# A change to a kernel

A Trainium2 kernel in raw Bass. Each change is traced through the code before it is run; then its result is given, and at the end why.

## The inputs

From the reference program:

~~~python
D_MODEL = 1024
BATCH = 1
SEQ = 512
DEPTH = 2
DEC_BATCH = 8
DEC_SEQ = 16
PAST_LEN = 512
CHUNK = 64
N_AB = (DEPTH + 1) // 2
N_ATT = DEPTH // 2
D_A = D_MODEL // 2
HEAD_A = 64
H_A = D_A // HEAD_A
DECAY_LORA = 64
AAA_LORA = 64
GATE_LORA = 128
A_COLS = 3 * D_A + DECAY_LORA + AAA_LORA + GATE_LORA
LNX_EPS = 64e-5
D_B = D_MODEL - D_A
GROUP_CH = 16
N_GROUPS = D_B // GROUP_CH
P_STATE = 64
AB_COLS = A_COLS + D_B
HEAD_DIM = 64
N_HEADS = D_MODEL // HEAD_DIM
N_KV = 4
GQ = N_HEADS // N_KV
WINDOW = 128
WIN_CHUNKS = WINDOW // CHUNK
WIN_BUF = min(WINDOW, PAST_LEN)
QKV_COLS = (N_HEADS + 2 * N_KV) * HEAD_DIM
SCALE = HEAD_DIM ** -0.5
D_FF = 4 * D_MODEL
RMS_EPS = 1e-6
kernel_name = 'hybrid_rwkv7_s5_swa_stream_step'
~~~

The reference program's inputs, by name, type and shape:

~~~text
x_prompt: float32 [1, 512, 1024]
x_sample: float32 [8, 16, 1024]
state_rwkv: float32 [1, 8, 8, 64, 64]
state_shift: float32 [1, 8, 1792]
state_ssm_re: float32 [1, 8, 32, 64]
state_ssm_im: float32 [1, 8, 32, 64]
cache_k: float32 [1, 8, 128, 4, 64]
cache_v: float32 [1, 8, 128, 4, 64]
norm_mix: float32 [2, 1024]
norm_ffn: float32 [2, 1024]
ab_w_in: float32 [1, 1024, 2304]
ab_mu: float32 [1, 1792]
rwkv_w0: float32 [1, 512]
rwkv_w2: float32 [1, 64, 512]
rwkv_a0: float32 [1, 512]
rwkv_a2: float32 [1, 64, 512]
rwkv_g2: float32 [1, 128, 512]
rwkv_k_k: float32 [1, 512]
rwkv_k_a: float32 [1, 512]
rwkv_r_k: float32 [1, 8, 64]
rwkv_lnx_w: float32 [1, 512]
rwkv_lnx_b: float32 [1, 512]
s5_lam_re: float32 [1, 32, 64]
s5_lam_im: float32 [1, 32, 64]
s5_log_dt: float32 [1, 32]
s5_b_re: float32 [1, 32, 64, 16]
s5_b_im: float32 [1, 32, 64, 16]
s5_c_re: float32 [1, 32, 16, 64]
s5_c_im: float32 [1, 32, 16, 64]
s5_d: float32 [1, 512]
s5_w_glu: float32 [1, 512, 512]
ab_w_out: float32 [1, 1024, 1024]
att_w_qkv: float32 [1, 1024, 1536]
att_q_norm: float32 [1, 64]
att_k_norm: float32 [1, 64]
att_sinks: float32 [1, 16]
att_w_out: float32 [1, 1024, 1024]
ffn_w1: float32 [2, 1024, 4096]
ffn_w2: float32 [2, 4096, 1024]
~~~

## The kernel

This version passes the check below. Parts that the changes do not touch are left out, as marked.

~~~python
from contextlib import ExitStack
import concourse.bass as bass
from concourse import mybir
F32 = mybir.dt.float32
F32R = mybir.dt.float32r
ALU = mybir.AluOpType
ACT = mybir.ActivationFunctionType
AX = mybir.AxisListType
P = 128
D = 1024
KT = D // P
NP_TOK, NB, ST = 512, 8, 16
T = NP_TOK + NB * ST
HALF = T // 2
NPAIR = 4
# ... lines 16 to 30 left out
GELU_C = 0.7978845608028654
# ... lines 32 to 35 left out
N_IN, N_OUT, N_FF, N_QKV = 9, 4, 4, 6
# ... lines 37 to 52 left out
C_ID, C_ONE, C_BD, C_PS, C_SS = 0, 1, 2, 3, 4
# ... lines 54 to 60 left out
def hybrid_step(nc, xT, w, prm, cst, shift, w2a2, g2, wglu, bc5, h05, s0, ckT, cv, cko, cvo,
                y, o_shift, o_srw, o_prw, o_s5p, o_s5s, o_kv, o_ck, o_cv):
    with ExitStack() as ctx:
        def sb(name, shape, dt=F32, c=ctx):
            return c.enter_context(nc.sbuf_tensor(name, shape, dt))
        PS = ctx.enter_context(nc.psum_tensor("PS", [P, 8, 512], F32))
        X = sb("X", [P, KT, T])
        WR = sb("WR", [P, 2, SLOT])
# ... lines 69 to 75 left out
        KN = sb("KN", [P, 20])
# ... lines 77 to 99 left out
        with ExitStack() as c3:
# ... lines 101 to 112 left out
            Z = sb("Z", [P, A_TILES, ZW], F32, c3)
# ... lines 114 to 129 left out
            with ExitStack() as c5:
# ... lines 131 to 137 left out
                GX = sb("GX", [P, T], F32, c5)[:, :]
# ... lines 139 to 145 left out
            WG = WR[:, 0].rearrange("p (k c) -> p k c", k=4)
            GO = [Z[:, 13, 0:T], GX, Z[:, 4, 0:T], Z[:, 8, 0:T]]
# ... lines 148 to 216 left out
        LS, ARS = O0, [AR2, AR1]
# ... lines 218 to 223 left out
        IDN, ONES, BD = cstt(C_ID), cstt(C_ONE), cstt(C_BD)
# ... lines 225 to 245 left out
        unit_evac = sem("unit_evac")
# ... lines 247 to 263 left out
        glu_done, glu_tanh, glu_out = sem("glu_done"), sem("glu_tanh"), sem("glu_out")
        shift_ready, lowrank_in, s0_in = sem("shift_ready"), sem("lowrank_in"), sem("s0_in")
        srw_stored, prw_stored = sem("srw_stored"), sem("prw_stored")
        ln_inv, ln_spread, ln_scaled = sem("ln_inv"), sem("ln_spread"), sem("ln_scaled")
# ... lines 268 to 270 left out
        kk_inv, kk_spread, b_ready, bk_ready = sem("kk_inv"), sem("kk_spread"), sem("b_ready"), sem("bk_ready")
# ... lines 272 to 274 left out
        bonus_sum, bonus_ready = sem("bonus_sum"), sem("bonus_ready")
# ... lines 276 to 281 left out
        pool_made, gh_done, gh_ready = sem("pool_made"), sem("gh_done"), sem("gh_ready")
        shifted, rate_ready, bo_ready = sem("shifted"), sem("rate_ready"), sem("bo_ready")
        gs_done, gs_ready, se_done, se_ready = sem("gs_done"), sem("gs_ready"), sem("se_done"), sem("se_ready")
        st_done, st_ready = sem("st_done"), sem("st_ready")
        oo_done, o_ready, ln_sum, ln_sq, ln_sd, ab_out = (sem("oo_done"), sem("o_ready"), sem("ln_sum"),
                                                          sem("ln_sq"), sem("ln_sd"), sem("ab_out"))
# ... lines 288 to 298 left out
        AO = N_IN + N_OUT + MLP + N_QKV
# ... lines 300 to 310 left out
        for name, n in [("in", N_IN), ("out", N_OUT)] + mlp_stages[0] + [("qkv", N_QKV), ("ao", N_OUT)] + mlp_stages[1]:
# ... lines 312 to 359 left out
        def group_banks(g, at):
            n = len(GROUPS[g])
            return PS[:, BANK[g]:BANK[g] + 2, at:at + 64 * n].rearrange("p c (i k) -> p i c k", k=64)
        def wa_bank(p, low):
            return 4 if p == 0 else 6
        LN_AT = 272
        def kk_at(p):
            return 0 if p == 0 else 256
# ... lines 368 to 374 stand in the diff
            return [g for g in range(3) if LEVELS[g] > l]
        def lvn(p, l, g):
            return p * LV_PAIR + sum(len(active(m)) for m in range(l)) + active(l).index(g)
        @block.sync
        def _(sp):
            sp.dma_start(PR[:, :], prm).then_inc(params_in, 16)
            sp.dma_start(X[:, 0], xT[:, 0]).then_inc(x_in[0], 16)
            sp.dma_start(WR[:, 0], w[0]).then_inc(w_in[0], 16)
            for k in range(1, KT):
                sp.dma_start(X[:, k], xT[:, k]).then_inc(x_in[k], 16)
            sp.dma_start(CS[:, 0:2 * P], cst[:, 0:2 * P]).then_inc(ones_in, 16)
            sp.dma_start(WR[:, 1], w[1]).then_inc(w_in[1], 16)
            sp.dma_start(CS[:, 2 * P:C_RST], cst[:, 2 * P:C_RST]).then_inc(cst_in, 16)
            def load(i):
                for r in range(2):
                    sp.wait_ge(w_split, 4 * i + (2 * r - 2))
                    sp.dma_start(WR[:, r], w[bass.ds(2 * i + r, 1)].rearrange("a p c -> p (a c)")).then_inc(w_in[r], 16)
            def load_in(n):
                sp.wait_ge(w_split, 2 * n - 2)
                sp.dma_start(WR[:, n % 2], w[n]).then_inc(w_in[n % 2], 16)
            def toeplitz(j5):
                sp.wait_ge(gs5_evac, j5 + 1)
                sp.dma_start(GD[j5], GS5).then_inc(gd_out, 16)
                sp.wait_ge(gd_out, 16 * (j5 + 1))
                if j5 > 0:
                    sp.wait_ge(y5_done, j5)
                rows = GD[j5].rearrange("(g c) x -> c g x", c=16)
                for n in range(L5):
                    sp.dma_start(TOE[16 * (7 - n):16 * (8 - n), :, 16 * n:P], rows[:, :, 0:P - 16 * n]).then_inc(toe_in, 16)
# ... lines 404 to 415 left out
            sp.wait_ge(w_split, 2 * N_IN)
            sp.dma_start(WG, wglu).then_inc(glu_w_in, 16)
            for a in range(4):
                sp.wait_ge(g_out, a + 1)
                sp.dma_start(YD[a], UC[:, a].rearrange("p g c -> p (g c)")).then_inc(gd_out, 16)
                sp.wait_ge(gd_out, 16 * (a + 5))
            for a in range(4):
                rows = YD[a].rearrange("(t c) (g n) -> g c t n", c=16, g=8)
                for g in range(8):
                    sp.dma_start(UF[16 * g:16 * g + 16, a], rows[g]).then_inc(y_relayout[a], 16)
            for k in range(KT):
                if k != 4:
                    sp.dma_start(X[:, k], xT[:, k]).then_inc(x_in[k], 16)
            sp.wait_ge(glu_done, 8)
            sp.wait_ge(cs_ready, NPAIR)
            sp.dma_start(X[:, 4], xT[:, 4]).then_inc(x_in[4], 16)
            sp.dma_start(WR[:, 0], w[N_IN + 1]).then_inc(w_in[0], 16)
            sp.wait_ge(w_split, 2 * N_IN + 2)
            sp.dma_start(WR[:, 1], w[N_IN + 2]).then_inc(w_in[1], 16)
            with sp.Fori((N_IN + 3) // 2, SLOTS // 2) as i:
                load(i)
            if SLOTS % 2:
                sp.wait_ge(w_split, 2 * (SLOTS - 2))
                sp.dma_start(WR[:, 0], w[SLOTS - 1]).then_inc(w_in[0], 16)
        @block.gpsimd
        def _(pool):
# ... lines 442 to 489 left out
            def mix(tile, dst):
# ... lines 491 to 494 left out
                o(gt(dst, dst, prm_col("mu", tile).broadcast_to((P, T)), M))
                gt(dst[:, 0:NP_TOK], dst[:, 0:NP_TOK], Z[:, tile, 1:1 + NP_TOK], A)
                return gt(ds_, ds_, zp[:, :, 1:1 + ST], A)
            def masked(a, src):
                four = (P, 4, 2, 64)
                return gt(TM3[:, a].rearrange("p b (h k) -> p b h k", h=2), src.unsqueeze(1).broadcast_to(four),
                          ROWM.unsqueeze(2).unsqueeze(3).broadcast_to(four), M).then_inc(pool_made, 1)
            def rwkv():
                pool.wait_ge(mixed, 3)
                mix(0, RKV[:, 0]).then_inc(r_mixed, 1)
                pool.wait_ge(unit_done, 2 * N_IN)
                nc.gpsimd.memset(SG[:, 0], 0.0).then_inc(pool_made, 1)
                pool.dma_start(WX[:, :], w[N_IN]).then_inc(wh_in[N_IN % 2], 16)
# ... lines 508 to 528 left out
            for i in (N_IN + 1, N_IN + 2):
                if i == N_IN + 2:
                    pool.wait_ge(ab_out, NPAIR - 1)
# ... lines 532 to 539 left out
        def _(pe):
# ... lines 541 to 553 left out
            def slot_as_ready(name, xh, xl, kt, wait, order, L=None):
# ... lines 555 to 561 left out
                if s0 > 0:
                    pe.wait_ge(unit_evac, 2 * s0 - (2 if name in ("qkv", "up00") else 0))
# ... lines 564 to 584 left out
            def slot(name, i, u, xh, xl, kt, first=None, between=None):
# ... lines 586 to 590 left out
                for j in range(2):
                    bank = first[j] if first else 2 * j
                    if name == "in" and i == 2:
                        pe.wait_ge(unit_evac, j + 1)
                    elif bank < 4:
                        pe.wait_ge(unit_evac, 2 * i + (2 * s0 + j - 1))
# ... lines 597 to 658 left out
            def glu(j, h, ks=range(4)):
                if j == 0 and h == 0:
                    pe.wait_ge(glu_w_in, 16)
                    pe.wait_ge(b_ready, 2)
                if j == 0 and h == 0:
                    for k in range(4):
                        pe.wait_ge(y_relayout[k], 16 * 8)
                if h == 1:
                    pe.wait_ge(glu_tanh, 2 * j + 1)
                for k in ks:
                    last = mm(PS[:, 7, 0:HALF], WG[:, k, j * P:(j + 1) * P],
                              UF[:, k, 4 * h:4 * h + 4, :].rearrange("p t c -> p (t c)"), start=(k == 0), stop=(k == 3))
                if ks[-1] == 3:
                    last.then_inc(glu_done, 1)
            def halves(bank, a, x):
                for h in range(2):
                    last = mm(PS[:, bank + h, 0:HALF], a, x[:, h * HALF:(h + 1) * HALF], start=True, stop=True)
                return last
# ... lines 677 to 727 left out
            def ln_squares(p):
                pe.wait_ge(ln_sq, p + 1)
                for t in range(5):
                    last = mm(PS[:, 5, LN_AT + 2 * t:LN_AT + 2 * t + 2], LO(p)[:, t * P:(t + 1) * P], BD[:, 0:P:64],
                              start=True, stop=True)
                last.then_inc(ln_sum, 1)
            def ln_back(p):
                pe.wait_ge(ln_inv, p + 1)
                pe.wait_ge(*((b_ready, p + 3) if p + 2 < NPAIR else (ln_sq, p + 1)))
                for t in range(5):
                    last = mm(PS[:, ln_bank(p) + t // 4, (t % 4) * P:(t % 4 + 1) * P], LS[:, t * P:(t + 1) * P], IDN,
# ... lines 739 to 742 left out
                pe.wait_ge(lowrank_in, 32)
                halves(ln_bank(p), G2[:, p * P:(p + 1) * P], TL[:, 1]).then_inc(ln_sum, 1)
# ... lines 745 to 755 stand in the diff
                return slice(64 * x, 64 * x + 64)
            def chain(p, c):
# ... lines 758 to 762 left out
                last.then_inc(st_done, 1)
            def outputs(p):
                pe.wait_ge(st_ready, (p + 1) * NCH)
                pe.wait_ge(se_ready, p + 1)
                if p + 1 < NPAIR:
                    pe.wait_ge(glu_tanh, 2 * p + 4)
                for c in range(NCH):
                    for hh in range(2):
                        mm(PS[half(hh), 6 + c // 5, (c % 5) * CH:(c % 5 + 1) * CH], SG[half(hh), c],
                           RT(p)[half(hh), c * CH:(c + 1) * CH], start=True, stop=True)
                for s in range(NB):
# ... lines 774 to 867 left out
            def tile_gh(p, g):
                pe.wait_ge(au_ready, 3 * p + g + 2)
                reads(p, g)
                for i, t in enumerate(GROUPS[g]):
# ... lines 872 to 878 left out
                    for c, hh in QUADS:
                        last = mm(PS[half(hh), BANK[g] + c, ah:ah + 64], TOK[half(c), t, 1, half(hh)], TOK[half(c), t, 2, half(hh)],
# ... lines 881 to 887 stand in the diff
                        mm(PS[half(hh), 6 + c, 64 * t:64 * t + 64], AU[half(c), t, hh, 1], GM[half(c), br:br + 64],
                           start=True, stop=False)
# ... lines 890 to 923 left out
            def front(p):
                pe.wait_ge(bk_ready, 2 * (p + 1))
                pe.wait_ge(feat_ready, p + 1)
                if p > 0:
                    pe.wait_ge(gh_ready, 2 * p)
                    pe.wait_ge(gs_ready, 2 * p)
                def step(c):
                    if p > 0:
# ... lines 932 to 963 stand in the diff
                first_level(p, 1)
                first_level(p, 2)
                values_in(p)
            def middle(p):
                nxt, prev = p + 1 < NPAIR, p > 0
                level_x(p, 0)
                level_t(p, 0)
                if prev:
# ... lines 972 to 974 left out
                if nxt:
# ... lines 976 to 978 left out
                if nxt:
                    wa(p + 1, 1)
                tile_au(p, 2)
                if prev:
                    ln_squares(p - 1)
                if nxt:
# ... lines 985 to 989 left out
                if nxt:
                    kk_back(p + 1)
                level_t(p, 4)
            def end(p):
                nxt, prev = p + 1 < NPAIR, p > 0
                tile_au(p, 0)
                if prev:
# ... lines 997 to 999 left out
                if prev:
                    gate(p - 1)
                else:
                    glu(0, 0)
                    glu(0, 1)
                tile_gh(p, 1)
                sample_h(p)
                if nxt:
                    bonus(p + 1)
                outputs_in(p)
                sample_end(p)
            def rwkv():
                kk(0)
                kk_back(0)
                bonus(0)
# ... lines 1015 to 1037 left out
            def out_products(q):
                r = (N_IN + q) % 2
                wh, wl = [x.rearrange("p (k c) -> p k c", k=4) for x in ((WX[:, :], WY[:, :]) if q == 0 else (WH[:, r], WL[:, r]))]
                xh, xl = (XH5, XL5) if q < 2 else (XHB, XLB)
                pe.wait_ge(w_split, 2 * (N_IN + q + 1))
                pe.wait_ge(xn_lo, KT + (4 if q < 2 else 8))
                for j in range(4):
                    bank, n = (2 * (j % 2) if q < 3 else 2 * j), 4 * q + j
                    if n < 2:
                        pe.wait_ge(gh_ready, 2 * NPAIR)
                    elif n < 10:
                        pe.wait_ge(part_evac, n - 1)
                    elif n < 14:
                        pe.wait_ge(unit_evac, 2 * N_IN + n - 9)
                    else:
                        pe.wait_ge(ab_out, NPAIR)
# ... lines 1054 to 1072 left out
            def value_rows(lo, hi):
                pe.wait_ge(unit_evac, unit0("qkv") + 4)
# ... lines 1075 to 1100 left out
            def scores(i):
                kv, t = i // KV_UNITS, i % KV_UNITS
                if i == 0:
                    pe.wait_ge(vw_ready, NCH + NB)
                    pe.wait_ge(kv_ready, 2)
                elif i == UNITS - 1:
                    pe.wait_ge(sm_exp, i)
                elif i > 1:
                    pe.wait_ge(sm_exp, i - 1)
                bank = score_bank(i)
                if t < 4:
                    pe.wait_ge(unit_evac, unit0("qkv") + 2 * kv + 6)
                    for c in range(2):
                        n = 2 * t + c
                        for g in range(4):
                            half, t2 = g % 2, g // 2
                            r = slice(64 * half, 64 * half + 64)
                            q = Q[r, 2 * kv + t2, n * CH:(n + 1) * CH]
                            if n == 0:
                                last = mm(PS[0:64, bank + half, t2 * P + 64:t2 * P + P], q, KD[r, kv, 0:CH],
                                          start=True, stop=True)
                            else:
                                last = mm(PS[64 * c:64 * c + 64, bank + half, t2 * P:(t2 + 1) * P], q,
                                          KD[r, kv, (n - 1) * CH:(n + 1) * CH], start=True, stop=True)
                else:
                    pe.wait_ge(qs_ready, kv + 1)
                    pe.wait_ge(ks_ready, kv + 1)
                    pe.wait_ge(ks_in, 16 * max(kv + 1, 2))
                    for b in range(NB):
                        for half in range(2):
                            r = slice(64 * half, 64 * half + 64)
                            last = mm(PS[32 * (b % 4):32 * (b % 4) + 32, bank + half, (b // 4) * KEYS:(b // 4 + 1) * KEYS],
                                      QS[r, kv, b], KS(kv)[r, b], start=True, stop=True)
                last.then_inc(sc_done, 1)
# ... lines 1135 to 1142 left out
            def values(i):
                kv, t = i // KV_UNITS, i % KV_UNITS
                pe.wait_ge(pt_ready, i + 1)
                if i >= 1:
                    pe.wait_ge(o_lo, i)
                if t < 4:
                    for c in range(2):
                        for half in range(2):
                            out = PS[64 * half:64 * half + 64, 7, 0:256].rearrange("p (a c q) -> p a c q", a=2, c=2)
                            g = 4 * (i % 2) + 2 * half
                            last = mm(out[:, :, c], VW[:, 2 * t + c, kv * 64:kv * 64 + 64],
                                      PT[:, g:g + 2, c * 64:c * 64 + 64], start=True, stop=True)
                else:
                    pe.wait_ge(cache_in, 16)
                    for b in range(NB):
                        for half in range(2):
                            out = PS[64 * half:64 * half + 64, 7, 0:256].rearrange("p (a b q) -> p a b q", a=2, b=NB)
                            last = mm(out[:, :, b], VS[0:KEYS, b, kv * 64:kv * 64 + 64],
                                      PT[0:KEYS, 4 * (i % 2) + 2 * half + b // 4, 32 * (b % 4):32 * (b % 4) + 32],
# ... lines 1162 to 1172 stand in the diff
                if n not in GAPS:
                    return
# ... lines 1175 to 1179 left out
            def query_slot(p):
# ... lines 1181 to 1184 left out
                for j in range(2):
                    wc = slice(j * P, (j + 1) * P)
                    for h in range(2):
                        if j == 0 and h == 0:
                            if p == 0:
                                pe.wait_ge(unit_evac, u0 + 5)
# ... lines 1191 to 1193 left out
                        elif j == 0:
                            pe.wait_ge(unit_evac, u0 + 2 * i)
# ... lines 1196 to 1198 left out
                        else:
                            pe.wait_ge(unit_evac, u0 + 2 * i + 1)
# ... lines 1201 to 1208 left out
            def ao_part(j, ks, hs=(0, 1)):
# ... lines 1210 to 1213 left out
                for k in ks:
# ... lines 1215 to 1222 left out
            def qkv_attention():
# ... lines 1224 to 1249 left out
                values(17)
# ... lines 1251 to 1262 left out
            def up_slot(l, g, i, beside_norm=False):
# ... lines 1264 to 1266 left out
                for j in range(2):
                    if i == 0:
                        if j == 0:
                            pe.wait_ge(x_added, added(l, g, -5))
                        else:
                            pe.wait_ge(unit_evac, 16 * g + 2 * (at - 1))
                    elif j == 0 and i == 1:
                        pe.wait_ge(unit_evac, 16 * g + 2 * (at - 1))
# ... lines 1275 to 1349 left out
        def _(act):
# ... lines 1351 to 1354 left out
            def h2(ap):
                return ap.rearrange("p (h t) -> p h t", h=2)
            def norm_high(L, k):
# ... lines 1358 to 1365 left out
                fn(xh[:, k], X[:, k], ACT.Copy, scale=prm_col("g", 8 * L + k)).then_inc(xn_hi, 1)
# ... lines 1367 to 1371 left out
            def norm(L, n):
# ... lines 1373 to 1379 left out
                fn(h2(RSTD), halves(norm_bank(L)), ACT.Sqrt, bias=prm_col("eps"), scale=1.0 / D).then_inc(rms_ready, 1)
            def u_out(a):
                act.wait_ge(unit_evac, a + 3)
# ... lines 1383 to 1391 left out
            def s5_scalars():
# ... lines 1393 to 1396 left out
                fn(S5[:, 9], S5[:, 7], ACT.Sin, bias=prm_col("halfpi"), scale=-1.0).then_inc(s5_fn, 1)
# ... lines 1398 to 1411 left out
            def ends(j5):
# ... lines 1413 to 1416 left out
                fn(RHO[:, :, 1:NCP], S5[:, 10, 4 * j5:4 * j5 + 4].unsqueeze(2).broadcast_to((P, 4, NCP - 1)), ACT.Copy)
# ... lines 1418 to 1420 left out
            def gelu_square(j5):
# ... lines 1422 to 1426 left out
                fn(GQ.rearrange("p i j c -> p i (j c)"), PS[:, 6:8, 0:4 * NC5], ACT.Square, scale=GELU_ROOT).then_inc(g_sq, 1)
            def gelu_tanh(j5):
# ... lines 1429 to 1433 left out
                fn(GT.rearrange("p i j c -> p (i j c)"), GQ.rearrange("p i j c -> p (i j c)"), ACT.Tanh,
                   scale=GELU_C).then_inc(g_tanh, 1)
            def low_ranks():
                act.wait_ge(mixed, 1)
                fn(TL[0:64, 0], TL[0:64, 0], ACT.Tanh).then_inc(lora_act, 1)
                o(fn(TL[:, 1], TL[:, 1], ACT.Tanh, scale=0.5))
                fn(TL[:, 1], TL[:, 1], ACT.Copy, bias=0.5, scale=0.5).then_inc(lora_act, 1)
            def in_stage():
# ... lines 1442 to 1477 left out
                kk_root(0)
                gelu_square(3)
                gelu_tanh(3)
                act.wait_ge(shift_ready, 17)
                act.dma_start(o_shift, ZL[:, :, :]).then_inc(stored, 16)
            def glu(j, h):
                act.wait_ge(glu_done, 2 * j + h + 1)
                fn(GO[j][:, h * HALF:(h + 1) * HALF], PS[:, 7, 0:HALF], ACT.Tanh, scale=0.25).then_inc(glu_tanh, 1)
            def squares(p):
                act.wait_ge(mixed, 2 * p + 2)
                if p == 0:
                    act.wait_ge(stored, 16 * 4)
                else:
                    act.wait_ge(feat_ready, p)
                fn(TP[:, 4], RKV[:, 1], ACT.Square, scale=prm_col("k_k", p)).then_inc(kk_sq, 1)
            def low_rank(p, low):
                act.wait_ge(wa_done, 2 * p + low + 1)
                fn(h2(TP[:, 2 + low]), halves(wa_bank(p, low)), ACT.Tanh, bias=HP[:, 4 * low + p:4 * low + p + 1],
                   scale=0.5).then_inc(wa_act, 1)
            def kk_root(p):
                act.wait_ge(kk_sum, p + 1)
                fn(KN[:, 0:10], PS[:, 5, kk_at(p):kk_at(p) + 10], ACT.Sqrt).then_inc(kk_norm, 1)
            def decays(p):
# ... lines 1501 to 1503 left out
                fn(TP[:, 1], TP[:, 1], ACT.Exp, scale=-1.0).then_inc(decay_exp, 1)
# ... lines 1505 to 1528 left out
            def finish_center(p):
                act.wait_ge(ln_sum, 3 * p + 1)
                fn(h2(LC(p)), halves(ln_bank(p)), ACT.Copy)
                fn(h2(LO(p)), halves(ln_bank(p)), ACT.Square).then_inc(ln_sq, 1)
            def rate_in(p):
                act.wait_ge(wa_act, 2 * p + 1)
                fn(TP[:, 0], TP[:, 2], ACT.Copy, bias=-0.5 * EXPM05, scale=-0.5 * EXPM05).then_inc(rate_ready, 1)
            def bonus_bias(p):
                act.wait_ge(bonus_ready, p + 1)
                fn(BO[p % 3], BO[p % 3], ACT.Identity, bias=prm_col("lnb", p)).then_inc(bo_ready, 1)
            def mix_shift(tile, dst):
                ds_ = dst[:, NP_TOK:T].rearrange("p (b t) -> p b t", b=NB)
                zp = Z[:, tile, 1 + NP_TOK:ZW].rearrange("p (b t) -> p b t", b=NB)
                fn(dst[:, 0:NP_TOK], Z[:, tile, 0:NP_TOK], ACT.Copy, scale=prm_col("mu", tile))
                fn(ds_, zp[:, :, 0:ST], ACT.Copy, scale=prm_col("mu", tile)).then_inc(shifted, 1)
# ... lines 1544 to 1549 left out
            def next_values(p):
                act.wait_ge(tr_done, 5 * p)
                act.wait_ge(bonus_ready, p)
                mix_shift(8 + p, RKV[:, 2])
            def finish_sd(p):
                act.wait_ge(ln_sum, 3 * p + 2)
                fn(KN[:, 10:20], PS[:, 5, LN_AT:LN_AT + 10], ACT.Sqrt, bias=prm_col("eps_ln"), scale=1.0 / 64).then_inc(ln_sd, 1)
# ... lines 1557 to 1559 left out
            def tiles(p):
                nxt, prev = p + 1 < NPAIR, p > 0
                if p == 0:
                    act.wait_ge(y5_done, 4)
                    act.dma_start(G2[:, :], g2).then_inc(lowrank_in, 16)
                for i, t in enumerate(TOK_ORDER):
                    act.wait_ge(tr_done, 5 * p + i + 1)
# ... lines 1567 to 1576 stand in the diff
                    glu(p, 1)
                    state_out(p - 1)
                bonus_bias(p)
                tile_u0(p)
                if prev:
                    act.wait_ge(oo_done, p)
                act.dma_start(S0[:, :, :], s0[p]).then_inc(s0_in, 16)
                level_t(p, 0)
                if nxt:
                    squares(p + 1)
                if prev:
                    finish_center(p - 1)
                if not nxt:
                    ab_high(4)
                level_t(p, 1)
                if nxt:
# ... lines 1593 to 1597 left out
                if nxt:
# ... lines 1599 to 1602 left out
                if nxt:
# ... lines 1604 to 1607 left out
                if prev:
                    finish_sd(p - 1)
                level_t(p, 3)
                level_t(p, 4)
                tile_au(p, 1, 0)
                tile_au(p, 2, 1)
                if not prev:
                    glu(0, 0)
                    glu(0, 1)
                tile_o0(p)
                act.wait_ge(se_ready, p + 1)
                act.dma_start(o_srw[p], SRO[:, :, :]).then_inc(srw_stored, 16)
            def rwkv():
                for p in range(NPAIR):
                    tiles(p)
# ... lines 1623 to 1632 left out
            def ab_high(k):
                if k < 4:
                    act.wait_ge(ab_out, k + 1)
                    fn(XHB[:, k], Z[:, k, 0:T], ACT.Copy).then_inc(xn_hi, 1)
                else:
# ... lines 1638 to 1641 left out
                    fn(prompt_cols(XH5[:, k - 4]), GO5[k - 4][:, :, 0:NCP], ACT.Copy, scale=0.25)
                    for h in range(2):
                        last = fn(sample_cols(XH5[:, k - 4], h), GO5[k - 4][:, :, NCP + h * NB:NCP + (h + 1) * NB], ACT.Copy,
                                  scale=0.25)
# ... lines 1646 to 1651 left out
            def up_even(l, g, i):
                act.wait_ge(unit_evac, 16 * g + (unit0(f"up{l}0") + 2 * i + 1))
# ... lines 1654 to 1658 left out
            def up_odd(l, g, i):
                t0 = UNIT_SUMS[i][1]
                act.wait_ge(unit_evac, 16 * g + (unit0(f"up{l}0") + 2 * i + 2))
                fn(halves(4 * (i % 2) + 2), h2(SC[:, 1]), ACT.Square).then_inc(h_hi, 1)
# ... lines 1663 to 1689 left out
            def square(m):
                u0, t = unit0("qkv"), NORM_TILES[m]
                act.wait_ge(unit_evac, u0 + QKV_TILES.index(t) + 1)
# ... lines 1693 to 1695 left out
            def key_root(m):
                act.wait_ge(qk_sum, m + 1)
                fn(h2(SC[:, 2 + m]), halves(4 + 2 * m), ACT.Sqrt, bias=prm_col("eps"), scale=1.0 / 64).then_inc(qk_rms, 1)
            def query_root(p):
# ... lines 1700 to 1702 left out
                fn(KN[:, :], PS[:, 1, 0:20], ACT.Sqrt, bias=prm_col("eps_q")).then_inc(qk_rms, 1)
# ... lines 1704 to 1710 left out
            def exps(i):
# ... lines 1712 to 1718 left out
                for g in range(4):
                    c = 10 * (g % 2) + 2 * t + g // 2
                    last = fn(ee(i)[:, g * kk:(g + 1) * kk], PS[:, score_bank(i) + g // 2, (g % 2) * kk:(g % 2 + 1) * kk], ACT.Exp,
                              bias=sm[1][:, g:g + 1], scale=RQ[:, kv, c:c + 1] if t < 4 else 1.0, accum_out=sm[4][:, g:g + 1])
# ... lines 1723 to 1731 left out
            def out_high(i):
                act.wait_ge(pv_done, i + 1)
                ps, dst = o_tiles(i, XHB)
                fn(dst, ps, ACT.Copy).then_inc(o_hi, 1)
            def cached_keys(kv):
                act.dma_start(KS(kv)[:, :, 0:CH], ckT[:, kv]).then_inc(ks_in, 16)
            def qkv_attention():
# ... lines 1739 to 1753 left out
                square(3)
                for q in range(UNITS + 1):
# ... lines 1756 to 1767 stand in the diff
                        square(4 + 2 * p)
                    if q == 6:
# ... lines 1770 to 1773 left out
                out_high(17)
                transposed(18)
                out_high(18)
                transposed(19)
                out_high(19)
# ... lines 1779 to 1794 left out
            for k in range(KT):
                act.wait_ge(unit_evac, unit0("dn13") + k + 1)
# ... lines 1797 to 1799 left out
        def _(dve):
# ... lines 1801 to 1804 left out
            def h2(ap):
                return ap.rearrange("p (h t) -> p h t", h=2)
# ... lines 1807 to 1818 left out
            def evac_in(u):
# ... lines 1820 to 1837 left out
                last.then_inc(unit_evac, 1)
# ... lines 1839 to 1966 left out
            def s5_samples(j5):
                pr = slice(4 * j5, 4 * j5 + 4)
                two = (P, 2, 4, NB)
                p8 = [PW[:, ri, pr, L5:L5 + 1].unsqueeze(1).broadcast_to(two) for ri in range(2)]
# ... lines 1971 to 1981 left out
            def s5_states(j5):
# ... lines 1983 to 1985 left out
                e = [ET[:, ri, pr].unsqueeze(1).broadcast_to(both) for ri in range(2)]
# ... lines 1987 to 2034 left out
            def gelu_out(j5):
                dve.wait_ge(g_tanh, j5 + 1)
                stt(UC[:, j5].rearrange("p (i j) c -> p i (j c)", i=2), GT.rearrange("p i j c -> p i (j c)"), 1.0,
                    PS[:, 6:8, 0:4 * NC5], A, M).then_inc(g_out, 1)
            def glu(j):
                dve.wait_ge(glu_tanh, 2 * j + 2)
                stt(GO[j], GO[j], 1.0, UF[:, j].rearrange("p t c -> p (t c)"), A, M).then_inc(glu_out, 1)
            def decay_sums(p):
                T1, T2, T3 = [TP[:, a] for a in range(3)]
                if p > 0:
                    dve.wait_ge(bk_ready, 2 * p)
# ... lines 2046 to 2065 left out
            def kk_inverse(p):
                dve.wait_ge(kk_norm, p + 1)
                o(ts(KN[:, 0:10], KN[:, 0:10], 1e-12, None, ALU.max))
                o(v.reciprocal(KN[:, 0:10], KN[:, 0:10]))
                v.tensor_copy(TP[:, 4].rearrange("p (a c) -> p a c", c=64),
                              KN[:, 0:10].unsqueeze(2).broadcast_to((P, 10, 64))).then_inc(kk_inv, 1)
            def kk_scale(p):
# ... lines 2073 to 2075 left out
                stt(T4, T4, 1.0, T5, A, M).then_inc(b_ready, 1)
            def beta_kappa(p):
                dve.wait_ge(b_ready, p + 1)
# ... lines 2079 to 2091 left out
            def bonus(p):
                dve.wait_ge(bonus_sum, p + 1)
                tt(h2(BO[p % 3]), halves(bonus_bank(p)), h2(RKV[:, 2]), M).then_inc(bonus_ready, 1)
            def finish_1(p):
                dve.wait_ge(oo_done, p + 1)
                dve.wait_ge(o0_ready, p + 1)
                tt(h2(LO(p)), halves(6), h2(O0), A).then_inc(o_ready, 1)
# ... lines 2099 to 2106 stand in the diff
                   M).then_inc(ln_scaled, 1)
                dve.wait_ge(ln_scaled, p + 1)
                dve.wait_ge(bo_ready, p + 1)
                o(stt(LC(p), LC(p), prm_col("lnw", p), BO[p % 3], M, A))
            def finish_5(p):
                dve.wait_ge(ln_sum, 3 * p + 3)
                tt(Z[:, p, 0:T].rearrange("p (h t) -> p h t", h=2), halves(ln_bank(p)), h2(LC(p)), M).then_inc(ab_out, 1)
# ... lines 2114 to 2118 left out
            def in_stage(steps):
# ... lines 2120 to 2187 left out
                dve.wait_ge(unit_evac, 2 * N_IN - 2)
# ... lines 2189 to 2194 left out
                dve.wait_ge(unit_evac, 2 * N_IN)
# ... lines 2196 to 2203 left out
            def tile_gm(p, g):
# ... lines 2205 to 2219 left out
                tt(ba, ba, I64.unsqueeze(1).unsqueeze(1).broadcast_to((P, 2, n, 64)), A).then_inc(gm_ready, 1)
            def tile_first(p, g):
# ... lines 2222 to 2227 left out
                tt(tv[:, 1], PS[:, BANK[g]:BANK[g] + 2, 256:256 + 64 * n].rearrange("p h (i k) -> p i h k", k=64),
                   half_mask(C_U1).unsqueeze(1).unsqueeze(1).broadcast_to(three), M).then_inc(tt_first, 1)
            def level_x(p, l):
                for g in active(l):
                    n = len(GROUPS[g])
                    dve.wait_ge(lx_done, lvn(p, l, g) + 1)
                    tt(XM[:, 256 * g:256 * g + P * n].rearrange("p (i h k) -> p i h k", h=2, k=64),
                       PS[:, BANK[g]:BANK[g] + 2, 0:64 * n].rearrange("p h (i k) -> p i h k", k=64),
                       half_mask(C_LV + 64 * l).unsqueeze(1).unsqueeze(1).broadcast_to((P, n, 2, 64)), M).then_inc(xm_ready, 1)
# ... lines 2237 to 2240 left out
            def tile_gh(p, g):
# ... lines 2242 to 2250 left out
                tt(gg, group_banks(g, 256), I64.unsqueeze(1).unsqueeze(1).broadcast_to(four), A)
                tile_rt(p, g).then_inc(gh_ready, 1)
            def sample_rt(p):
                dve.wait_ge(gs_done, 2 * p + 1)
                tile_rt(p, 2)
                tt(GS[:, 0].rearrange("p (c b) k -> p c b k", c=2), PS[:, 4:6, 256:512].rearrange("p c (b k) -> p c b k", b=4),
                   I64.unsqueeze(1).unsqueeze(1).broadcast_to((P, 2, 4, 64)), A).then_inc(gs_ready, 1)
            def sample_hs(p):
                dve.wait_ge(gs_done, 2 * p + 2)
                four = (P, 2, 4, 64)
                pend = PEND[:, p % 2, NCH:NCH + NB].rearrange("p (c b) -> p c b", c=2).unsqueeze(3).broadcast_to(four)
                tt(GS[:, 1].rearrange("p (c b) k -> p c b k", c=2),
                   PS[:, 4:6, 0:256].rearrange("p c (b k) -> p c b k", b=4), pend, M).then_inc(gs_ready, 1)
            def sample_state(p):
# ... lines 2265 to 2267 left out
                pend = PEND[:, p % 2, NCH:NCH + NB].unsqueeze(2).broadcast_to((P, NB, 64))
# ... lines 2269 to 2289 left out
            def middle(p):
                nxt, prev = p + 1 < NPAIR, p > 0
                level_x(p, 0)
                if nxt:
# ... lines 2294 to 2296 left out
                if prev:
                    glu(p)
                if nxt:
                    mix_in(3 * p + 2, p + 1, RKV[:, 0]).then_inc(r_mixed, 1)
                level_x(p, 2)
                if nxt:
# ... lines 2303 to 2306 left out
                if nxt:
# ... lines 2308 to 2311 left out
                if prev:
# ... lines 2313 to 2315 left out
                if nxt:
# ... lines 2317 to 2321 left out
            def end(p):
                nxt, prev = p + 1 < NPAIR, p > 0
                if prev:
                    dve.wait_ge(prw_stored, 16 * p)
                    finish_4(p - 1)
                if nxt:
                    bonus_terms(p + 1)
                tile_gh(p, 0)
# ... lines 2330 to 2340 stand in the diff
                        dve.wait_ge(y_relayout[a], 16 * 8)
                    glu(0)
# ... lines 2343 to 2364 left out
            def out_add(q, j):
# ... lines 2366 to 2368 left out
                else:
                    dve.wait_ge(unit_done, 2 * (N_IN + q + 1))
                if q < 2:
                    dve.wait_ge(x_in[k], 32)
                tt(h2(X[:, k]), halves(bank), h2(X[:, k]), A).then_inc(part_evac if q < 2 else unit_evac, 1)
# ... lines 2374 to 2386 left out
            def add_tiles(name, L):
                dve.wait_ge(unit_evac, unit0(name))
                for k in range(KT):
                    u = unit0(name) + k
                    dve.wait_ge(unit_done, u + 1)
                    xk = h2(X[:, k])
                    dve.wait_ge(x_in[k], 32 if k == 0 else 48)
                    tt(xk, halves(2 * (k % 2)), xk, A).then_inc(unit_evac, 1)
# ... lines 2395 to 2419 left out
            def up_pair(l, g, i):
# ... lines 2421 to 2424 left out
                def evacuate(j):
                    dve.wait_ge(unit_done, 16 * g + (u + j + 1))
                    stt(h2(SC[:, j]), halves(bank + 2 * j), 0.0, h2(RSTD), ALU.max, M).then_inc(unit_evac, 1)
# ... lines 2428 to 2511 left out
            def query_inv(p):
                dve.wait_ge(qk_rms, p + 3)
                v.reciprocal(RQ[:, p], KN[:, :]).then_inc(qk_inv, 1)
            def spread_in(p):
# ... lines 2516 to 2518 left out
                tt(SPL.rearrange("p (a h c) -> p a h c", a=2, h=2),
                   RQ[:, p].rearrange("p (a t h) -> p a t h", a=2, h=2)[:, :, 4].unsqueeze(3).broadcast_to((P, 2, 2, 64)),
                   prm_cols("qrow").unsqueeze(1).unsqueeze(1).broadcast_to((P, 2, 2, 64)), M).then_inc(qk_inv, 1)
            def qkv_evac(j):
# ... lines 2523 to 2525 left out
                tt(h2(dst), halves(2 * (j % 2)), h2(RSTD), M).then_inc(unit_evac, 1)
            def query_evac(p, j, h):
# ... lines 2528 to 2532 left out
                tt(Q[:, tile, cols], PS[:, h, 0:HALF], RSTD[:, cols], M).then_inc(part_evac if h == 0 else unit_evac, 1)
# ... lines 2534 to 2555 left out
            def unit_views(i):
                kv, kk = i // KV_UNITS, P if i % KV_UNITS < 4 else KEYS
                sink = (SK[:, 4 * kv:4 * kv + 4].rearrange("p (a b) -> p a b", a=2) if kk == P
                        else SK[:, 16 + 2 * kv:18 + 2 * kv].unsqueeze(2).broadcast_to((P, 2, 2)))
# ... lines 2560 to 2578 left out
            def over_sum(i):
# ... lines 2580 to 2583 left out
                tt(e, e, sm[5].unsqueeze(3).broadcast_to(shape), M).then_inc(sm_p, 1)
            def out_low(i):
                dve.wait_ge(o_hi, i + 1)
                ps, dst = o_tiles(i, XLB)
                _, hi = o_tiles(i, XHB)
                tt(dst, ps, hi.bitcast(F32), S_).then_inc(o_lo, 1)
            def qkv_attention():
# ... lines 2591 to 2603 left out
                for q in range(UNITS + 1):
                    p, n = q // KV_UNITS, q % KV_UNITS
                    if n == (4 if p < 3 else 1):
# ... lines 2607 to 2612 stand in the diff
                        query_inv(p)
# ... lines 2614 to 2621 stand in the diff
                        new_keys(2 + q // 16)
                over_sum(UNITS - 1)
                out_low(17)
                out_low(18)
                out_low(19)
# ... lines 2627 to 2655 left out
def constants():
# ... lines 2657 to 2672 left out
    tiles.append(np.broadcast_to(np.where(t < NP_TOK, t % CH, t % ST) != 0, (P, T)))
# ... lines 2674 to 2756 left out
~~~

## The check

Each version is built for the chip and then run in the instruction-level simulator with its race detector on. The run must end, and the outputs must be finite and agree with the reference within bounds. A version can fail by a data race, a semaphore race, a deadlock, NaN or inf, wrong values, a read of memory that it has not written, or a refusal by the build. The simulator fills memory that was never written with NaN and refuses most reads of bytes that still belong to an earlier tile.

## Change 1, to the kernel above

~~~diff
--- before.py
+++ after.py
@@ -368,7 +368,7 @@
         def kk_back_bank(p):
             return 4 if p == 0 else 6
         def bonus_bank(p):
-            return 2 if p == 0 else 6
+            return 2 if p == 0 else 0
         def ln_bank(p):
             return 4 if p == NPAIR - 1 else 6
         def active(l):
@@ -745,11 +745,9 @@
             def bonus(p):
                 pe.wait_ge(bonus_in, p + 1)
                 if p > 0:
-                    pe.wait_ge(b_ready, p + 1)
+                    pe.wait_ge(gh_ready, 2 * p - 1)
                 else:
                     pe.wait_ge(unit_evac, 2 * N_IN)
-                if p > 0:
-                    pe.wait_ge(*((glu_tanh, 2) if p == 1 else (ab_out, p - 1)))
                 halves(bonus_bank(p), BD, BO[p % 3]).then_inc(bonus_sum, 1)
             QUADS = [(c, hh) for c in range(2) for hh in range(2)]
             def half(x):
@@ -881,7 +879,7 @@
                                   start=False, stop=True)
                 last.then_inc(gh_done, 1)
             def outputs_in(p):
-                pe.wait_ge(*((bonus_ready, p + 2) if p + 1 < NPAIR else (ab_out, p)))
+                pe.wait_ge(*((glu_tanh, 2) if p == 0 else (ab_out, p)))
                 for t in range(5):
                     for c, hh in QUADS:
                         br = gm_at(t, hh, 1)
@@ -932,32 +930,33 @@
                         chain(p - 1, c)
                 by_token(p, 0)
                 step(1)
-                if p == 0:
-                    pe.wait_ge(unit_evac, 2 * N_IN - 1)
+                pe.wait_ge(*((unit_evac, 2 * N_IN - 1) if p == 0 else (bonus_ready, p + 1)))
                 gram(p, 0)
                 step(2)
                 if p > 0:
                     pe.wait_ge(se_ready, p)
                 by_token(p, 1)
+                if p > 0:
+                    glu(p, 0, range(0, 2))
                 step(3)
                 if p == 0:
                     pe.wait_ge(bonus_ready, 1)
                 gram(p, 1)
+                if p > 0:
+                    glu(p, 0, range(2, 4))
                 step(4)
                 by_token(p, 2)
-                if p > 0:
-                    glu(p, 0, range(0, 2))
                 step(5)
                 by_token(p, 3)
-                if p > 0:
-                    glu(p, 0, range(2, 4))
                 step(6)
                 by_token(p, 4)
+                if p > 0:
+                    glu(p, 1, range(0, 2))
                 step(7)
+                if p > 0:
+                    glu(p, 1, range(2, 4))
                 pe.wait_ge(tok_ready, 5 * p + 5)
                 gram(p, 2)
-                if p > 0:
-                    glu(p, 1)
                 first_level(p, 0)
                 if p > 0:
                     outputs(p - 1)
@@ -1162,11 +1161,11 @@
                                       start=True, stop=True)
                 last.then_inc(pv_done, 1)
             def attend(i):
-                scores(i)
+                if i >= 3:
+                    values(i - 3)
                 if i >= 2:
                     transposes(i - 2)
-                if i >= 3:
-                    values(i - 3)
+                scores(i)
             def gap(p, n):
                 if n == 90:
                     query_back(p)
@@ -1567,10 +1566,10 @@
                     fn(TOK[:, t, 0:4].rearrange("p a c -> p (a c)"), PS[:, TOK_BANK[i], :], ACT.Copy).then_inc(tok_ready, 1)
                     if nxt and i == 1:
                         next_keys(p + 1)
-                    if nxt and i == 2:
+                    if prev and i == 2:
+                        glu(p, 0)
+                    if nxt and i == 3:
                         next_reads(p + 1)
-                if prev:
-                    glu(p, 0)
                 if nxt:
                     next_values(p + 1)
                 if prev:
@@ -1756,12 +1755,12 @@
                     p, n = q // KV_UNITS, q % KV_UNITS
                     if n == 0 and p < 4:
                         query_root(p)
+                    if q >= 4:
+                        out_high(q - 4)
                     if n == 4 and p < 3:
                         square(5 + 2 * p)
                     if q >= 3:
                         transposed(q - 3)
-                    if q >= 4:
-                        out_high(q - 4)
                     if q >= 1:
                         exps(q - 1)
                     if n == 2 and p < 3:
@@ -2099,8 +2098,8 @@
             def finish_3(p):
                 dve.wait_ge(ln_sd, p + 1)
                 o(v.reciprocal(KN[:, 10:20], KN[:, 10:20]))
-                tt(LS.rearrange("p (a c) -> p a c", c=64), KN[:, 10:20].unsqueeze(2).broadcast_to((P, 10, 64)),
-                   ONES[:, 0:64].unsqueeze(1).broadcast_to((P, 10, 64)), M).then_inc(ln_inv, 1)
+                v.tensor_copy(LS.rearrange("p (a c) -> p a c", c=64),
+                              KN[:, 10:20].unsqueeze(2).broadcast_to((P, 10, 64))).then_inc(ln_inv, 1)
             def finish_4(p):
                 dve.wait_ge(ln_spread, p + 1)
                 tt(LC(p), LC(p), PS[:, ln_bank(p):ln_bank(p) + 2, :].rearrange("p a c -> p (a c)")[:, 0:T],
@@ -2330,11 +2329,10 @@
                 if prev:
                     finish_5(p - 1)
                 tile_gh(p, 1)
-                if nxt:
-                    bonus(p + 1)
                 sample_hs(p)
                 if nxt:
                     reads_in(p + 1)
+                    bonus(p + 1)
                 sample_state(p)
                 if not prev:
                     for a in range(4):
@@ -2607,6 +2605,8 @@
                         sample_queries(p)
                     if n == 4 and p < 3:
                         query_evac(p, 1, 1)
+                    if q >= 4:
+                        out_low(q - 4)
                     if q >= 1:
                         less_max(q - 1)
                     if n == 0 and p < 4:
@@ -2614,8 +2614,6 @@
                         spread_in(p)
                     if 1 <= n <= 3 and p < 3:
                         query_evac(p, n // 3, 1 if n == 2 else 0)
-                    if q >= 4:
-                        out_low(q - 4)
                     if q >= 2:
                         over_sum(q - 2)
                     if q in (6, 16):
~~~

### Trace

1. Hunks in order.
- `bonus_bank(p)` for p>0: banks 6-7 become 0-1.
- PE `bonus(p)`: waits `b_ready` p+1 and `glu_tanh` 2 / `ab_out` p-1 go; `gh_ready` 2p-1 comes.
- PE `outputs_in`: `bonus_ready` p+2 becomes `glu_tanh` 2 at p=0, `ab_out` p otherwise.
- PE `front`: `bonus_ready` p+1 before `gram(p, 0)`; the glu pieces (bank 7) move earlier, and h=1 is split.
- PE `attend`: values, transposes, scores instead of scores, transposes, values.
- ACT `tiles`: `glu(p, 0)` after token copy i=2; `next_reads` at i=3.
- ACT attention: `out_high` before `square` and `transposed`.
- DVE `finish_3`: multiply by ONES becomes `tensor_copy` into LS.
- DVE `end`: `bonus(p + 1)` after `sample_hs` and `reads_in`.
- DVE attention: `out_low` before `less_max`.

2. Are banks 0-1 free when bonus(p+1) is written? PE `end(p)` issues it with `gh_ready` ≥ 2p+1. DVE increments `gh_ready` once per group, `tile_gh(p, 0)` first and `tile_gh(p, 1)` later, so 2p+1 means group 0 of pair p has been read, `tile_rt` included. Group 0's bank follows from the old p=0 guard: `gram(0, 0)` needs `unit_evac` 17, the evacuation of unit 16, which sits in bank 0. `gram(0, 1)` needs `bonus_ready` 1, and bonus 0 is in bank 2. So `BANK[0]` is 0. Sample work reads `PS[:, 4:6...]`. The bank of `sample_end` is not printed, but `gram(p, 0)` writes banks 0-1 before the `se_ready` wait, so it is not there. p+1=1 needs 1, p+1=3 needs 5; both are reachable.

3. Who overwrites the bonus result? `halves` takes 320 columns in each of banks 0 and 1. The next writer is `gram(p+1, 0)`, now behind `bonus_ready` p+2, which DVE raises after its read. After pair 3 there is no bonus, and `out_products` waits for `gh_ready` 8.

4. What did the removed waits protect? `b_ready` p+2 stood for the read of `kk_back(p+1)` in banks 6-7, and `outputs_in(p)` now meets those banks without bonus in between. At p=0, `glu(0, 0)` precedes it on PE with `pe.wait_ge(b_ready, 2)`. At p=1 and 2, `ln_back(p-1)` waits for `b_ready` (p-1)+3 = p+2; its call is in unprinted lines, but `gate(p-1)` and the `ab_out` p wait presuppose it through `finish_4` and `finish_5`. At p=3 there is no next kk_back.
The bank 7 tanh input at p=0 is covered by `glu_tanh` 2. For p≥1, `ab_out` = p means that `finish_5(p-1)` has read `ln_bank`. Nothing is left uncovered in 6-7.

5. Can the new waits close a cycle? DVE `end(p)`: `tile_gh(p, 0)`, `finish_5(p-1)`, `tile_gh(p, 1)`, `sample_hs`, `reads_in`, `bonus`, `sample_state`. PE: gate, `tile_gh(p, 1)`, `sample_h`, bonus, `outputs_in`, `sample_end`. `sample_hs` needs `sample_h`, which is issued before bonus. `sample_end` needs `sample_hs`, which precedes DVE bonus. PE bonus needs `bonus_terms` and `tile_gh(p, 0)`, both early. `reads_in` is unprinted; the shift it can need comes from ACT's token loop, before ACT's end work. No cycle.

6. `reads_in(p+1)` now runs before bonus(p+1). Bonus reads PSUM and `RKV[:, 2]`, and writes `BO[(p+1) % 3]`; `reads_in` was already free to run before the front. ACT `next_values(p+2)` overwrites `RKV[:, 2]` only after `bonus_ready` p+1 for its argument minus one, so the operand is still held.

7. glu in `front(p)`, p=1: k0-1 after `by_token(1, 1)`, k2-3 after `gram(1, 1)`, giving `glu_done` 3. ACT: token copies 0, 1, 2, then `glu(1, 0)`, giving `glu_tanh` 3. `by_token(1, 2)` follows the completed h=0 on PE, so copy 2 can be served. h=1 waits for `glu_tanh` 2p+1 = 3 after `by_token(1, 4)`; ACT needs only tokens 0-2 for that. ACT `glu(1, 1)` follows `next_values(2)`, which needs `tr_done` 10 and `bonus_ready` 2, then `glu_tanh` 4 frees `outputs(0)`. At p=3 the values are 7 and 8, the same shape. The ranges (0,2) and (2,4) give start at k=0, stop at k=3 and one increment.

8. Does something else occupy bank 7 at the earlier point? Token banks: the old order put `by_token(p, 3)` inside the h=0 accumulation and `by_token(p, 2)` directly before it with no token wait, so those are not bank 7. `TOK_BANK[0]` and `[1]` are not printed. The other holder is O0 of pair p-1, in 6-7, read by ACT `tile_o0(p-1)`. The old glu followed `by_token(p, 2)`, which may have carried a token wait that implied this read. The new one follows `chain(p-1, 1)` and `(p-1, 2)`. With 0-3 taken by grams, 4-5 apparently by tokens and 7 by an open glu accumulation, the chain must fit in bank 6, which itself needs O0 evacuated first. That wait would be in the unprinted chain or `by_token` lines. The printed text shows no fault, but this remains partly inferred.

9. GO targets of the earlier tanh: GX, Z4, Z8 for p=1, 2, 3. Z4 and Z8 are the pair 0 key and value tiles, consumed a pair or more earlier. `next_reads` one token later keeps the order keys, reads, values of `shifted`.

10. `finish_3`: input `KN[:, 10:20]` broadcast to (P,10,64), output LS viewed the same, 640 columns. `kk_inverse` uses the identical form. The reciprocal is wrapped by `o(...)` as before, and a copy equals multiplication by one. Legal SBUF to SBUF.

11. `attend(i)`, i=5: `values(2)` needs `pt_ready` 3, from ACT `transposed(2)` at q=5, and `o_lo` 2, from `out_low(1)` at q=5. `transposed(2)` needs `transposes(2)` from attend(4); `out_high(1)` needs `pv_done` 2 from attend(4). `transposes(3)` needs `over_sum(3)` at DVE q=5, behind `less_max(4)`, which needs `scores(4)` from attend(4). Nothing at q=5 on ACT or DVE needs `scores(5)`. `scores(5)` needs `sm_exp` 4, from q=4. Last: `scores(19)` needs `sm_exp` 19, `exps(18)` at q=19, with `transposed(16)` fed by attend(18). First trips i=0..2 skip values. The query slot evacuations at q were already ahead of `over_sum(q-2)`, so attend(q) already depended on them.

12. Reuse in attention: `transposes(i-2)` follows `pt_ready` i-2, the guard on the transpose bank. `transposed(q-3)` rewrites the PT slot of unit q-5; `out_high(q-4)` before it waits for `pv_done` q-3, a stronger guard. Bank 7 is held by `o_lo` i, met by DVE after both reads. After attend(19) has done `values(16)`, `values(17)` follows as printed.

13. Weighing: the bank 0 bonus is closed by `gh_ready` 2p-1 and `bonus_ready` p+1, the bank 6-7 handover by `b_ready` in glu and `ln_back`, and the attention order has no cycle. The riskiest new access is the early glu write to bank 7 against `tile_o0(p-1)`, where the deciding wait is unprinted but the preceding chain needs it as well. The forecast is a pass, with a data race on bank 7 as the main alternative.

Verdict before the run: it passes the check (chance of passing: 77 in 100).

### Result

The version passed the check. It also gave the right result on a Trainium2 chip.

## Why change 1 passed

A near version failed with a data race:

~~~text
PsumBankConflict: PSUM bank conflict (core 0): DVE READ(PS) and the earlier PE WRITE(PS) both use PSUM bank 6, partitions 0-31, and nothing orders them: the earlier instruction is PE instruction #1710 and engine DVE is only synchronized with PE instructions through #1692.
Prior Instruction I-2536 :  PE Matmult out=[dt.float32@PS_set+3200:[[4096, 128], [1, 320]]] in=[dt.float32@UF_set+640:[[2560, 128], [1, 320]], dt.float32@WR_set+640:[[4096, 128], [1, 128]]] start_tensor_calc=False stop_tensor_calc=False tile_size=(128, 128) tile_position=(0, 0) 
[cut]
~~~

From that version to this one (the hunks that bear on the fault; 7 others are left out):

~~~diff
--- before.py
+++ after.py
@@ -363,5 +363,5 @@
         def wa_bank(p, low):
             return 4 if p == 0 else 6
-        LN_AT, GLU_AT = 272, 128
+        LN_AT = 272
         def kk_at(p):
             return 0 if p == 0 else 256
@@ -664,8 +664,10 @@
                     for k in range(4):
                         pe.wait_ge(y_relayout[k], 16 * 8)
+                if h == 1:
+                    pe.wait_ge(glu_tanh, 2 * j + 1)
                 for k in ks:
-                    last = mm(PS[:, 6 + h, GLU_AT:GLU_AT + HALF], WG[:, k, j * P:(j + 1) * P],
+                    last = mm(PS[:, 7, 0:HALF], WG[:, k, j * P:(j + 1) * P],
                               UF[:, k, 4 * h:4 * h + 4, :].rearrange("p t c -> p (t c)"), start=(k == 0), stop=(k == 3))
-                if h == 1 and ks[-1] == 3:
+                if ks[-1] == 3:
                     last.then_inc(glu_done, 1)
             def halves(bank, a, x):
@@ -940,15 +944,13 @@
                 gram(p, 1)
                 if p > 0:
-                    glu(p, 0, range(0, 2))
+                    glu(p, 0, range(2, 4))
                 step(4)
                 by_token(p, 2)
-                if p > 0:
-                    glu(p, 0, range(2, 4))
                 step(5)
                 by_token(p, 3)
+                step(6)
+                by_token(p, 4)
                 if p > 0:
                     glu(p, 1, range(0, 2))
-                step(6)
-                by_token(p, 4)
                 step(7)
                 if p > 0:
@@ -1478,7 +1480,7 @@
                 act.wait_ge(shift_ready, 17)
                 act.dma_start(o_shift, ZL[:, :, :]).then_inc(stored, 16)
-            def glu(j):
-                act.wait_ge(glu_done, j + 1)
-                fn(h2(GO[j]), PS[:, 6:8, GLU_AT:GLU_AT + HALF], ACT.Tanh, scale=0.25).then_inc(glu_tanh, 1)
+            def glu(j, h):
+                act.wait_ge(glu_done, 2 * j + h + 1)
+                fn(GO[j][:, h * HALF:(h + 1) * HALF], PS[:, 7, 0:HALF], ACT.Tanh, scale=0.25).then_inc(glu_tanh, 1)
             def squares(p):
                 act.wait_ge(mixed, 2 * p + 2)
~~~

The easiest place to break was the GLU product, whose pieces move to earlier places among the `step(c)` calls of `front(p)`. It stays right because `glu` writes only bank 7, `mm(PS[:, 7, 0:HALF], ...)`, and passes that bank from h=0 to h=1 through `pe.wait_ge(glu_tanh, 2 * j + 1)`.

The near version wrote `PS[:, 6 + h, GLU_AT:GLU_AT + HALF]`. Its message fits: `PS_set+3200` is 6·512+128, bank 6 at column 128. `UF_set+640` is k=1, h=0, and `WR_set+640` is k=1, j=1. That is `glu(1, 0, range(0, 2))`, placed there after `gram(p, 1)`. DVE was reading bank 6 and was synchronized with PE only through #1692, while the write is #1710. The reader is likely the evacuation of the previous pair's chain, whose lines are left out. Starting at column 128 does not help, because by the Trainium skill's PSUM page a collision is judged by bank and quadrant, not by address. The rule comes from that page and the message names the bank.

Two of the other moves hold, partly by printed waits. Bonus in banks 0-1 lies between `gh_ready` 2p-1 and `bonus_ready` p+1. In attention, `values(i - 3)` needs only work from earlier trips or from the same trip of ACT and DVE, none of which needs `scores(i)`.

The trace in hindsight. The forecast was right. Step 8 decided it: it took bank 7 as the GLU's own and put the chain in bank 6, and the near version's conflict of a DVE read in bank 6 agrees with that. It rested on left-out `chain`, `by_token` and bank-table lines; the pass settles its doubt about `tile_o0(p-1)` for the checker.

Step 6 is false where it says `RKV[:, 2]` is overwritten "only after `bonus_ready` p+1". `next_values(p+2)` waits for `bonus_ready` p+2, which is exactly the increment of `bonus(p+1)`; p+1 would not cover that read. The conclusion stands.

Steps 4 and 5 rest partly on unprinted call sites of `ln_back` and on `reads_in`. The counts of steps 2, 7 and 11 recount correctly.

To carry over. When matmuls are moved between the steps of another PE chain, check their PSUM bank, not their columns, against every other engine's reads over the whole new interval. When two halves then share one bank, check for a wait on the first half's reader before the second half starts.
